# A change to a kernel

A Trainium2 kernel in Tile. Each change is traced through the code before it is run; then its result is given, and at the end why.

## The inputs

From the reference program:

~~~python
D_MODEL = 1024
BATCH = 1
SEQ = 512
DEPTH = 1
CTX_LEN = 256
GRID_W = 64
D_FOURIER = D_MODEL // 2
FOURIER_GROUPS = 4
FOURIER_GROUP_DIM = D_FOURIER // FOURIER_GROUPS
D_REC = D_MODEL - D_FOURIER
REC_HEADS = 4
REC_HEAD_DIM = D_REC // REC_HEADS
CHUNK = 64
SUB_CHUNK = 16
N_EXPERTS = 16
EC_CAPACITY_FACTOR = 2
D_EXPERT = 2816
NORM_EPS = 1e-6
D_IN = D_FOURIER + 5 * D_REC
N_ADA = 6
kernel_name = "hybrid_fnet_hgrn2_ec_moe_dit"
_drawn_inputs = setup_inputs
def setup_inputs(seed: int = 0) -> dict:
    key = jax.random.key(seed)
    ks = jax.random.split(key, 20)
    nrm = lambda k, shape, s: jax.random.normal(k, shape, jnp.float32) * s
    D = D_MODEL
    return {
        "x": nrm(ks[0], (BATCH, SEQ, D), 1.0),
        "c": nrm(ks[1], (BATCH, D), 1.0),
        "ctx": nrm(ks[2], (BATCH, CTX_LEN, D), 1.0),
        "c_ctx": nrm(ks[3], (D,), 1.0),
        "w_ada": nrm(ks[4], (DEPTH, D, N_ADA * D), 0.5 * D ** -0.5),
        "b_ada": nrm(ks[5], (DEPTH, N_ADA * D), 0.01),
        "g_mix": 1.0 + nrm(ks[6], (DEPTH, D), 0.02),
        "w_in": nrm(ks[7], (DEPTH, D, D_IN), D ** -0.5),
        "w_fourier": nrm(ks[8], (DEPTH, FOURIER_GROUPS, FOURIER_GROUP_DIM, FOURIER_GROUP_DIM), FOURIER_GROUP_DIM ** -0.5),
        "lb_logits": nrm(ks[9], (DEPTH + 1, 2, D_REC), 0.5),
        "g_rec": 1.0 + nrm(ks[10], (DEPTH, D_REC), 0.02),
        "w_out": nrm(ks[11], (DEPTH, D, D), D ** -0.5),
        "g_ffn": 1.0 + nrm(ks[12], (DEPTH, D), 0.02),
        "w_router": nrm(ks[13], (DEPTH, D, N_EXPERTS), D ** -0.5),
        "w_exp_gate": nrm(ks[14], (DEPTH, N_EXPERTS, D, D_EXPERT), D ** -0.5),
        "w_exp_up": nrm(ks[15], (DEPTH, N_EXPERTS, D, D_EXPERT), D ** -0.5),
        "w_exp_down": nrm(ks[16], (DEPTH, N_EXPERTS, D_EXPERT, D), D_EXPERT ** -0.5),
        "g_final": 1.0 + nrm(ks[17], (D,), 0.02),
    }
def setup_inputs(seed=0):
    import zlib
    import numpy as np
    out = dict(_drawn_inputs(seed))
    spreads = {}
    factors = {'ctx': 8.0,
     'c_ctx': 8.0,
     'b_ada': 5.599,
     'g_mix': 8.0,
     'lb_logits': 8.0,
     'g_rec': 8.0,
     'g_ffn': 8.0,
     'g_final': 2.871}
    for name, (base, spread) in spreads.items():
        noise = np.random.default_rng([zlib.crc32(name.encode()), seed]).standard_normal(out[name].shape)
        drawn = base * np.exp(spread * noise) if base else spread * noise
        out[name] = __import__('jax').numpy.asarray(drawn.astype(out[name].dtype))
    for name, factor in factors.items():
        out[name] = (out[name] * factor).astype(out[name].dtype)
    return out
~~~

## The kernel

This version passes the check below. Parts that the changes do not touch are left out, as marked.

~~~python
from contextlib import ExitStack
import numpy as np
import concourse.bass as bass
from concourse import mybir
from concourse._compat import with_exitstack
from concourse.masks import make_identity
F32 = mybir.dt.float32
F32R = mybir.dt.float32r
BF16 = mybir.dt.bfloat16
I32 = mybir.dt.int32
AF = mybir.ActivationFunctionType
ALU = mybir.AluOpType
AX = mybir.AxisListType
PSUM = bass.MemoryType.PSUM
P = 128
S = 512
CT = 256
D = 1024
NK = D // P
NH = 4
NE = 16
CAP = 64
DE = 2816
HALF = DE // 2
EPS = 1e-6
NROW = HALF // P
NSLOT_L = 7
NSLOT_R = 6
ADA_AT = (1, 4)
ADA_END = 5
TURN_AT = (6, 7)
CTX_NORM = (2, 0)
CTX_TURN = ((2, 4), (3, 0), (3, 1), (3, 3))
CTX_MOD = ((3, 0), (3, 1), (3, 3), (3, 4))
WARM = (44, 0, 4, 0, 0, 6, 12)
TURN = 3.0
TURN1 = 1.3
INIT_AT = 4
CTXF = 3
C_COND = 0
C_BADA = 16
C_GMIX = 64
C_GFFN = 72
C_GREC = 80
C_LB = 84
C_GFIN = 100
C_VEC = 108
C_WR = 0
C_WF = 128
C_MAT = 640
K_CC = 0
K_SC = 128
K_MASK = 256
K_IOTA = 448
K_TRI = 512
K_ALL = 640
NPOS = S // 2 + 1
NEV = S // 4 + 1
def raw(ap, offset, dims):
    return bass.AP(ap.tensor, ap.offset + offset, [list(ap.ap[0])] + [list(d) for d in dims])
@with_exitstack
def hybrid_kernel(ctx: ExitStack, tc, x, ctxt, small, const, pos, w_ada, b_ada, w_in, w_out,
                  wg, wu, wd, out):
    nc = tc.nc
    nv, ns, ng, nt = nc.vector, nc.scalar, nc.gpsimd, nc.tensor
    ALL = slice(None)
    EN = mybir.EngineType
    front = ExitStack()
    ps = ctx.enter_context(tc.tile_pool(name="ps", bufs=1, space=PSUM))
    NB = {"acc": 4, "c": 2, "m": 1, "z": 1}
    def bank(tag, name):
        return ps.tile([P, 512], F32, tag=tag, bufs=NB[tag], name=name)
    pz = ctx.enter_context(tc.tile_pool(name="pz", bufs=1, side="left"))
    pk = tc.alloc_tile_pool(name="pk", bufs=1, side="left")
    p1b = tc.alloc_tile_pool(name="p1b", bufs=1, side="left")
    wst = tc.alloc_tile_pool(name="wst", bufs=1, side="right")
    hl = tc.alloc_tile_pool(name="hl", bufs=1, side="right")
    pc = tc.alloc_tile_pool(name="pc", bufs=1, side="left")
    sm = hl.tile([P, C_VEC], F32, name="sm")
    ns.dma_start(sm, small[:, :C_VEC])
    smm = hl.tile([P, C_MAT], F32, name="smm")
    cst = hl.tile([P, K_ALL], F32, name="cst")
    ident = pz.tile([P, P], F32, name="ident")
    make_identity(nc, ident)
    ones = pz.tile([P, 32], F32, name="ones")
    ng.memset(ones, 1.0)
    mhalf = pz.tile([P, 8], F32, name="mhalf")
    ng.memset(mhalf, -0.5)
    gt2b = pz.tile([P, 512], F32, name="gt2b")
    mask = cst[:, K_MASK:K_MASK + 192].rearrange("p (l t) -> p l t", l=6).bitcast(I32)
    one = ones[:, 0:1]
    def rms_scale(r_out, ss, n, width):
        nv.tensor_scalar(r_out, ss, 1.0 / width, EPS, op0=ALU.mult, op1=ALU.add)
        ng.tensor_tensor(r_out, r_out, mhalf[:, :n], op=ALU.pow)
    xlat = pk.tile([P, 4, D], F32, tag="rows", name="xlat")
    xctx = p1b.tile([P, 2, D], F32, tag="u", name="xctx")
    RB, SB = 4, 4
    def raw_tile(name):
        return wst.tile([P, 2, 512], F32, tag="raw", bufs=RB, name=name)
    def load_seg(col, kk, name):
        w = raw_tile(name)
        nc.sync.dma_start(w, w_in[kk * 256:(kk + 1) * 256, col:col + 512]
                          .rearrange("(a p) f -> p a f", p=P))
        return w
    def split_tile(w, name, low=None):
        wh = wst.tile([P, 2, 512], F32R, tag="wh", bufs=SB, name=f"{name}h")
        wl = wst.tile([P, 2, 512], F32R, tag="wl", bufs=SB, name=f"{name}l")
        ns.copy(wh, w)
        (low or nv).tensor_tensor(wl, w, wh.bitcast(F32), op=ALU.subtract)
        return wh, wl
    def mm3(o, a, b, start, stop):
        nt.matmul(o, lhsT=a[0], rhs=b[0], start=start, stop=False)
        nt.matmul(o, lhsT=a[1], rhs=b[0], start=False, stop=False)
        nt.matmul(o, lhsT=a[0], rhs=b[1], start=False, stop=stop)
    def pick(pair, sl):
        return (pair[0][sl], pair[1][sl])
# ... lines 117 to 119 left out
    lb = pz.tile([P, 2, NH], F32, name="lb")
    omlb = pz.tile([P, 2, NH], F32, name="omlb")
    lbt = pz.tile([P, 2, 8], F32, name="lbt")
    lbm = pz.tile([P, 8], F32, name="lbm")
    cs = hl.tile([P, NK, 32], F32, name="cs")
    ng.memset(cs, 0.0)
    cond = sm[:, C_COND:C_COND + 16].rearrange("p (k r) -> p k r", r=2)
    csig = pz.tile([P, NK, 2], F32, name="csig")
    bada = sm[:, C_BADA:C_BADA + 48]
    def ada_mm(acc, k, j, w, n):
        nt.matmul(acc[32 * j:32 * j + 32, :n], lhsT=cs[:, k, :], rhs=w,
                  start=(k == 0), stop=(k == NK - 1), tile_position=(0, 32 * j))
    a1 = pz.tile([P, 2, NK], F32, name="a1")
    sh1 = pz.tile([P, 2, NK], F32, name="sh1")
    class AdaFirst:
        def __init__(self, n):
            self.n = n
            if n % 2 == 0:
                w = p1b.tile([P, 2, 4, 256], F32, tag="v", name=f"adaw{n}_v")
                self.w = [w[:, 0], w[:, 1]] + [pc.tile([P, 4, 256], F32, tag=f"fctx{d}", name=f"adaw{n}_{d}")
                                               for d in range(2)]
            else:
                self.w = [wst.tile([P, 4, 256], F32, tag="wh" if t % 2 else "wl", bufs=SB, name=f"adaw{n}_{t}")
                          for t in range(4)]
            for t in range(4):
                h, a = divmod(t, 2)
                c0 = a * D + n * 256
                for half in range(2):
                    k0 = 4 * half + 2 * h
                    nc.sync.dma_start(self.w[2 * a + half][:, 2 * h:2 * h + 2],
                                      w_ada[k0 * P:(k0 + 2) * P, c0:c0 + 256].rearrange("(b p) d -> p b d", p=P))
        def part(self, t):
            if t == 0:
                self.acc = bank("m" if self.n == 0 else "z", f"adaA{self.n}")
            for b in range(2):
                for j in range(4):
                    k = 2 * t + b + 4 * (j % 2)
                    nt.matmul(self.acc[32 * j:32 * j + 32, :256], lhsT=cs[:, k, :],
                              rhs=self.w[j][:, 2 * t + b, :],
                              start=(t == 0 and b == 0), stop=(t == 1 and b == 1), tile_position=(0, 32 * j))
        def finish(self):
            n = self.n
            hs = slice(2 * n, 2 * n + 2)
            row = pc.tile([P, 256], F32, tag="gcc", bufs=2, name=f"adar{n}")
            nv.tensor_copy(row, self.acc[:, :256])
            tp = bank("m", f"adaT{n}")
            for i in range(2):
                nt.matmul(tp[:, 4 * i:4 * i + 4], lhsT=row[:, i * P:(i + 1) * P],
                          rhs=sel.rearrange("p a r -> p (a r)"), start=True, stop=True)
            src = raw(tp[:], 0, [[1, 2], [2, 2], [4, 2]])
            t = pc.tile([P, 2, 2], F32, tag="adat", bufs=2, name=f"adat{n}")
            nv.tensor_tensor(t, src[:, :, 1], bada[:, 8 + 2 * n:10 + 2 * n][:, None].to_broadcast([P, 2, 2]),
                             op=ALU.add)
            nv.scalar_tensor_tensor(a1[:, :, hs], t, 1.0,
                                    sm[:, C_GMIX:C_GMIX + 8][:, None, hs].to_broadcast([P, 2, 2]),
                                    op0=ALU.add, op1=ALU.mult)
            nv.tensor_tensor(sh1[:, :, hs], src[:, :, 0], bada[:, hs][:, None].to_broadcast([P, 2, 2]),
                             op=ALU.add)
    fq = p1b.tile([P, NH, 3, S], F32, tag="fq", name="xT_")
    xT = fq.rearrange("p h a s -> p (h a s)").rearrange("p (k n) -> p k n", n=S + CT)
    ssq = pz.tile([P, 6], F32, name="ssq")
    rr = pz.tile([P, 6], F32, name="rr")
    def norm_rows(i, rows):
        junk = p1b.tile([P, D], F32, tag="gg", name=f"junk{i}")
        ns.activation(junk, rows, AF.Square, accum_out=ssq[:, i:i + 1])
        rms_scale(rr[:, i:i + 1], ssq[:, i:i + 1], 1, D)
        nv.tensor_scalar(rows, rows, rr[:, i:i + 1], None, op0=ALU.mult)
    def turn_lat(tp, k, i):
        nt.transpose(tp[:, i * P:(i + 1) * P], xlat[:, i, k * P:(k + 1) * P], ident)
    def evict_lat(tp, k):
        (ns.copy if k % 2 else nv.tensor_copy)(xT[:, k, :S], tp)
    def turn_ctx(k):
        tp = bank("c", f"xTc{k}")
        for a in range(2):
            for i in range(2):
                nt.transpose(tp[:, (2 * a + i) * P:(2 * a + i + 1) * P],
                             xctx[:, i, (k + a) * P:(k + a + 1) * P], ident)
        (ns.copy if k % 4 else nv.tensor_copy)(xT[:, k:k + 2, S:], tp.rearrange("p (a n) -> p a n", a=2))
    hlA = hl.tile([P, 2, 4, S], F32R, name="hlA")
    hl2 = tc.alloc_tile_pool(name="hl2", bufs=1, side="right")
    hlB = hl2.tile([P, 2, 4, S], F32R, name="hlB")
    def lat(k, sl=ALL):
        t = hlB if k < 4 else hlA
        return (t[:, 0, k % 4, sl], t[:, 1, k % 4, sl])
    hctx = (pc.tile([P, NK, CT], F32R, name="hctx_h"), pc.tile([P, NK, CT], F32R, name="hctx_l"))
    CTX_LOW = lambda k: ng if k % 2 else nv
    mods = pc.tile([P, 4, S], F32, tag="adaacc", name="mods")
    def modulate(k, r, between=None):
        src = xT[:, k, :S] if r == 0 else xT[:, k, S:]
        hi, lo = lat(k) if r == 0 else pick(hctx, (ALL, k))
        ns.activation(hi, src, AF.Identity, bias=sh1[:, r, k:k + 1], scale=a1[:, r, k:k + 1])
        m = mods[:, k % 4, :S if r == 0 else CT]
        nv.tensor_scalar(m, src, a1[:, r, k:k + 1], sh1[:, r, k:k + 1], op0=ALU.mult, op1=ALU.add)
        if between:
            between()
        (nv if r == 0 else CTX_LOW(k)).tensor_tensor(lo, m, hi.bitcast(F32), op=ALU.subtract)
    class Segment:
        def __init__(self, name, col, rows, with_ctx, low=None):
            self.name, self.col, self.rows, self.with_ctx = name, col, rows, with_ctx
            self.al, self.low = None, low
            self.loaded = {}
            self.parts = {}
            self.ahead, self.follow = False, None
        def split(self, kk, a, high=None, low=None):
            if kk not in self.loaded:
                self.load(kk)
            if a == 0:
                self.parts[kk] = [wst.tile([P, 2, 512], F32R, tag=t, bufs=SB, name=f"{self.name}{kk}{t}")
                                  for t in ("wh", "wl")]
            w, (wh, wl) = self.loaded[kk], self.parts[kk]
            (high or ns.copy)(wh[:, a], w[:, a])
            if low:
                low.tensor_tensor(wl[:, a], w[:, a], wh[:, a].bitcast(F32), op=ALU.subtract)
                return
            ng.tensor_tensor(wl[:, a], w[:, a], wh[:, a].bitcast(F32), op=ALU.subtract)
        def load(self, kk):
            self.loaded[kk] = load_seg(self.col, kk, f"{self.name}{kk}r")
        def units(self, kk):
            if self.al is None:
                self.al = [bank("acc", f"{self.name}_l{i}") for i in range(4)]
                self.ac = [bank("c", f"{self.name}_c{i}") for i in range(2)] if self.with_ctx else []
            if kk in self.parts:
                w2 = self.parts.pop(kk)
            else:
                if kk not in self.loaded:
                    self.load(kk)
                w2 = split_tile(self.loaded.pop(kk), f"{self.name}{kk}", self.low)
            for a in range(2):
                k = 2 * kk + a
                if self.ahead and kk + 1 < 4:
                    self.split(kk + 1, a)
                elif self.ahead and self.follow:
                    self.follow.split(0, a)
                st, sp = k == 0, k == NK - 1
                w = pick(w2, (ALL, a))
                for i in range(4):
                    cb = slice(i * P, (i + 1) * P)
                    if self.rows:
                        mm3(self.al[i], lat(k, cb), w, st, sp)
                    else:
                        mm3(self.al[i], pick(w, (ALL, cb)), lat(k), st, sp)
                    yield
                if self.with_ctx and self.rows:
                    for i in range(2):
                        mm3(self.ac[i], pick(hctx, (ALL, k, slice(i * P, (i + 1) * P))), w, st, sp)
                        yield
                elif self.with_ctx:
                    for i in range(4):
                        cb = slice(i * P, (i + 1) * P)
                        mm3(self.ac[i // 2][:, (i % 2) * CT:(i % 2 + 1) * CT],
                            pick(w, (ALL, cb)), pick(hctx, (ALL, k)),
                            st and i % 2 == 0, sp and i % 2 == 1)
                        if i % 2:
                            yield
        def step(self, kk):
            for _ in self.units(kk):
                pass
    class AdaGroup:
        def __init__(self, g):
            self.g, self.acc = g, None
        def step(self, k):
            g = self.g
            if self.acc is None:
                self.acc = pc.tile([P, 2, D], F32, tag="adaacc", name=f"adaacc{g}")
            w = (adabuf[0][:, 0:2], adabuf[0][:, 2:4], adabuf[1])[k % 3]
            nc.sync.dma_start(w, w_ada[k * P:(k + 1) * P, g * 2048:(g + 1) * 2048]
                              .rearrange("p (a d) -> p a d", a=2))
            for a in range(2):
                if k == 0:
                    nv.tensor_scalar(self.acc[:, a], w[:, a], cs[:, k, :1], None, op0=ALU.mult)
                else:
                    nv.scalar_tensor_tensor(self.acc[:, a], w[:, a], cs[:, k, :1], self.acc[:, a],
                                            op0=ALU.mult, op1=ALU.add)
        def finish(self):
            g = self.g
            brow = pc.tile([P, 512], F32, tag="gcc", bufs=2, name=f"brow{g}")
            ng.memset(brow, 0.0)
            for j in range(4):
                c0 = g * 2048 + j * 512
                ng.dma_start(brow[32 * j:32 * j + 1, :], b_ada[:, c0:c0 + 512])
            row = pc.tile([P, 512], F32, tag="gcc", bufs=2, name=f"adag{g}")
            acc = bank("z", f"ada{g}")
            for j in range(4):
                nt.matmul(acc[32 * j:32 * j + 32], lhsT=ones, rhs=self.acc[:, j // 2, (j % 2) * 512:(j % 2 + 1) * 512],
                          start=True, stop=True, tile_position=(0, 32 * j))
            nv.tensor_tensor(row, acc, brow, op=ALU.add)
            tp = bank("m", f"adagT{g}")
            for i in range(4):
                nt.transpose(tp[:, i * P:(i + 1) * P], row[:, i * P:(i + 1) * P], ident)
            return row, raw(tp[:], 0, [[32, 4], [P, 4]])
    sq = Segment("q", 512, False, False)
    sff = Segment("ff", 1536, False, True, ng)
    sfb = Segment("fb", 2048, False, True, ng)
    sv = Segment("v", 1024, True, True, ng)
    sg = Segment("g", 2560, False, False, ng)
    su = Segment("u", 0, False, False, ng)
    sel = pz.tile([P, 2, 2], F32, name="sel")
    idv = ident.rearrange("p (a b r) -> p a b r", a=2, b=2)
# ... lines 318 to 321 left out
    def active(n):
        for _ in range(n):
            nt.transpose(idle[:, :P], ident, ident)
# ... lines 325 to 329 left out
    for kk in range(2):
        sq.load(kk)
    tps = [bank("acc", f"xTp{k}") for k in range(4)]
    for i in range(4):
        norm_rows(i, xlat[:, i, :])
# ... lines 335 to 373 left out
        for m, _ in enumerate(sq.units(n)):
# ... lines 375 to 395 left out
    fq = p1b.tile([P, NH, 3, S], F32, tag="fq", name="fq")
# ... lines 397 to 399 left out
    v_all = p1b.tile([P, 4, 512], F32, tag="v", name="v")
    v_lat = [v_all[:, i] for i in range(4)]
    s0 = p1b.tile([P, 2, NH, P], F32, name="s0")
    v_ctx = [pc.tile([P, 512], F32, name=f"vc{i}") for i in range(2)]
    fctx = [pc.tile([P, NH, CT], F32, tag=f"fctx{d}", name=f"fctx{d}") for d in range(2)]
    def gates_ctx(d, seg):
        for b in range(2):
            hs = slice(2 * b, 2 * b + 2)
            ns.activation(fctx[d][:, hs, :], seg.ac[b].rearrange("p (h n) -> p h n", h=2), AF.Sigmoid)
            for i in (2 * b, 2 * b + 1):
                nv.tensor_scalar(fctx[d][:, i, :], fctx[d][:, i, :], omlb[:, d, i:i + 1],
                                 lb[:, d, i:i + 1], op0=ALU.mult, op1=ALU.add)
    def gates_lat(d, seg, i):
        ns.activation(fq[:, i, d, :], seg.al[i], AF.Sigmoid)
        nv.tensor_scalar(fq[:, i, d, :], fq[:, i, d, :], omlb[:, d, i:i + 1], lb[:, d, i:i + 1],
                         op0=ALU.mult, op1=ALU.add)
    zero = pc.tile([P, CT], F32, name="zero")
    ng.memset(zero, 0.0)
    def ctx_states(d):
        gs = []
        for b in range(2):
            g = pc.tile([P, 2, CT], F32, tag="gcc", bufs=2, name=f"gcc{d}_{b}")
            ng.memset(g[:, :, CT - 1:CT] if d == 0 else g[:, :, 0:1], 1.0)
            for a in range(2):
                f = fctx[d][:, 2 * b + a, :]
                o, i_ = (g[:, a, CT - 2::-1], f[:, CT - 1:0:-1]) if d == 0 else (g[:, a, 1:], f[:, :CT - 1])
                nv.tensor_tensor_scan(o, i_, zero[:, :CT - 1], 1.0, ALU.mult, ALU.add)
            nv.scalar_tensor_tensor(g, fctx[d][:, 2 * b:2 * b + 2, :], -1.0, g, op0=ALU.add, op1=ALU.mult)
            gs.append(g)
        yield
        for b in range(2):
            tp = bank("m", f"kcT{d}_{b}")
            for a in range(2):
                for n in range(2):
                    nt.transpose(tp[:, (2 * a + n) * P:(2 * a + n + 1) * P], gs[b][:, a, n * P:(n + 1) * P], ident)
            kt = pc.tile([P, 4, P], F32, tag="kct", name=f"kct{d}_{b}")
            ns.copy(kt.rearrange("p a b -> p (a b)"), tp)
            yield
            so = bank("z", f"s0p{d}_{b}")
            for a in range(2):
                h = 2 * b + a
                for n in range(2):
                    nt.matmul(so[:, a * P:(a + 1) * P], lhsT=kt[:, 2 * a + n, :],
                              rhs=v_ctx[n][:, h * P:(h + 1) * P], start=(n == 0), stop=(n == 1))
            ns.activation(s0[:, d, 2 * b:2 * b + 2, :], so[:, :2 * P].rearrange("p (a e) -> p a e", a=2),
                          AF.Copy, scale=-1.0)
            yield
    adabuf = (pk.tile([P, 4, D], F32, tag="rows", name="adabuf0"),
              p1b.tile([P, 2, D], F32, tag="gg", name="adabuf1"))
    ag1, ag2 = AdaGroup(1), AdaGroup(2)
    for kk in range(4):
        sv.step(kk)
        ag1.step(2 * kk)
        ag1.step(2 * kk + 1)
    for i in range(4):
        ns.copy(v_lat[i], sv.al[i])
    for i in range(2):
        ns.copy(v_ctx[i], sv.ac[i])
    gt1b = hl.tile([P, D], F32, name="gt1b")
    arow1, atp = ag1.finish()
    sh2 = pz.tile([P, NK], F32, name="sh2")
    nv.tensor_copy(sh2.rearrange("p (j i) -> p j i", j=2), atp[:, 2:4, :])
    for j in range(2):
        src = arow1[32 * j:32 * j + 1, :]
        ns.dma_start(gt1b[:, j * 512:(j + 1) * 512],
                     bass.AP(src.tensor, src.offset, [list(src.ap[0]), [0, P], [1, 512]]))
    for kk in range(4):
        sff.step(kk)
        ag2.step(2 * kk)
        ag2.step(2 * kk + 1)
    gates_ctx(0, sff)
    for i in range(NH):
        gates_lat(0, sff, i)
    arow2, atp = ag2.finish()
    a2 = pz.tile([P, NK], F32, name="a2")
    nv.scalar_tensor_tensor(a2.rearrange("p (j i) -> p j i", j=2), atp[:, 0:2, :], 1.0,
                            sm[:, C_GFFN:C_GFFN + 8].rearrange("p (j i) -> p j i", j=2),
                            op0=ALU.add, op1=ALU.mult)
    for j in range(2):
        src = arow2[64 + 32 * j:65 + 32 * j, :]
        ns.dma_start(gt2b[64 * j:64 * j + 64, :],
                     bass.AP(src.tensor, src.offset, [list(src.ap[0]), [0, 64], [1, 512]]))
    cst0 = ctx_states(0)
    next(cst0)
    for kk in range(4):
        for n, _ in enumerate(sfb.units(kk)):
            if kk > 0 and n % 8 == 4:
                next(cst0, None)
    for _ in cst0:
        pass
    for i in range(2):
        gates_lat(1, sfb, i)
    gates_ctx(1, sfb)
    for i in range(2, NH):
        gates_lat(1, sfb, i)
    class Filler:
        def __init__(self):
            self.q = []
            self.due = []
            self.new = []
        def add(self, name, gen):
            self.q.append((name, gen))
        def post(self, fn):
            self.new.append(fn)
        def flush(self):
            for fn in self.due:
                fn()
            self.due, self.new = self.new, []
        def take(self, n):
            c = 0.0
            while n > 0 and self.q:
                try:
                    c = next(self.q[0][1]) or 0.65
                    self.flush()
                    n -= 1
                except StopIteration:
                    self.q.pop(0)
            if not self.q:
                self.flush()
                self.flush()
            return c
        def until(self, name):
            while any(nm == name for nm, _ in self.q):
                self.take(1)
    sg.ahead = su.ahead = True
    sg.follow = su
    for a in range(2):
        sg.split(0, a)
    gg = p1b.tile([P, NH, S], F32, tag="gg", name="gg")
    front.enter_context(tc.manual_schedule(engines={EN.PE, EN.DVE, EN.Activation, EN.Pool}))
    fill = Filler()
    early = pz.tile([P, 1], F32, name="early")
    ns.activation(early, fq[:, NH - 1, 1, :1], AF.Silu)
    def gate_out(i):
        ns.activation(gg[:, i, :], sg.al[i], AF.Silu)
    def g_units():
        for kk in range(4):
            for n, _ in enumerate(sg.units(kk)):
                if kk == 3 and n >= 4:
                    fill.post(lambda i=n - 4: gate_out(i))
                yield
    fill.add("g", g_units())
    for _ in ctx_states(1):
        fill.take(CTXF)
    pc.release()
    ph = tc.alloc_tile_pool(name="ph", bufs=1, side="left", reuse_waits="tile")
    mr = pk.tile([P, 2, NH, S], F32R, tag="rows", name="mr")
    mrh = [mr[:, 0, h, :] for h in range(NH)]
    mrl = [mr[:, 1, h, :] for h in range(NH)]
    HEADS = {}
    INIT = {}
    def head_init(h):
        f, q = fq[:, h, 0:2, :], fq[:, h, 2, :]
        X = ph.tile([P, 4, S], F32, tag="X", bufs=2, name=f"X{h}")
        kms = {}
        def merge(B, g):
            if g == 0:
                kms[B] = ph.tile([P, S], F32, tag="km", bufs=2, name=f"km{h}_{B}")
            ns.copy(kms[B].rearrange("p (n g b) -> p n g b", g=2, b=B)[:, :, g, :],
                    X[:, 3 * g, :].rearrange("p (n g b) -> p n g b", g=2, b=B)[:, :, g, :])
        ks = ph.tile([P, S], F32, tag="ks", bufs=1, name=f"ks{h}")
        Ts = [f]
        n = S // 2
        while n >= 4:
            Ts.append(ph.tile([P, 2, n], F32, tag=f"T{S // n}", bufs=1 if n >= S // 8 else 2, name=f"T{h}_{S // n}"))
            n //= 2
        def decay(i):
            v = Ts[i].rearrange("p s (n g) -> p s n g", g=2)
            (ng if i < 3 else nv).tensor_tensor(Ts[i + 1], v[:, :, :, 0], v[:, :, :, 1], op=ALU.mult)
# ... lines 569 to 582 left out
    def head_scores(h):
        X, ks, kms, merge, Ts, decay = INIT.pop(h)
        f, q = fq[:, h, 0:2, :], fq[:, h, 2, :]
        at = ph.tile([P, 4, P], F32, tag="at", bufs=2, name=f"at{h}")
        dg = ph.tile([P, 4, 32], F32, tag="dg", bufs=2, name=f"dg{h}")
        def quads(l, kf, qf):
            b = bank("c", f"sc{h}_{l}")
            for c in range(4):
                for qd in range(4):
                    t0 = c * P + qd * 32
                    nt.matmul(b[32 * qd:32 * qd + 32, 32 * c:32 * c + 32],
                              lhsT=kf(t0), rhs=qf(t0), start=True, stop=True,
                              tile_position=(0, 32 * qd))
            return b[:, :P].rearrange("p (c t) -> p c t", c=4)
        def take_scores(l, sc):
            if l == 1:
                ns.copy(dg, sc)
            else:
                nv.copy_predicated(dg, mask[:, l][:, None, :].to_broadcast([P, 4, 32]), sc)
        B = 1
        l = 1
        while B < P:
# ... lines 605 to 622 left out
            XA = X[:, 0:2, :].rearrange("p s (n g b) -> p s n g b", g=2, b=B)[:, :, :, 0, :]
            XB = X[:, 2:4, :].rearrange("p s (n g b) -> p s n g b", g=2, b=B)[:, :, :, 1, :]
# ... lines 625 to 650 left out
    def head_out(h):
        X, T, at = HEADS.pop(h)
        hc = slice(h * P, (h + 1) * P)
        st = ph.tile([P, 2, 3, P], F32, tag="st", name=f"st{h}")
        order = ((0, 1, 2), (3, 2, 1))
        kts = []
        def turn_keys(d):
            tp = bank("mz"[d], f"ktp{h}_{d}")
            for i, c in enumerate(order[d]):
                nt.transpose(tp[:, i * P:(i + 1) * P], X[:, 3 * d, c * P:(c + 1) * P], ident)
            kt = ph.tile([P, 3, P], F32, tag="kt", bufs=2, name=f"kt{h}_{d}")
            kts.append(kt)
            fill.post(lambda: ns.copy(kt.rearrange("p a b -> p (a b)"), tp[:, :384]))
        def states(d):
            dp = bank("mz"[d], f"dS{h}_{d}")
            for i, c in enumerate(order[d]):
                nt.matmul(dp[:, i * P:(i + 1) * P], lhsT=kts[d][:, i, :], rhs=v_lat[c][:, hc],
                          start=True, stop=True)
            def update():
                for i, c in enumerate(order[d]):
                    prev = s0[:, d, h, :] if i == 0 else st[:, d, i - 1, :]
                    nv.scalar_tensor_tensor(st[:, d, i, :], prev, T[:, d, c:c + 1],
                                            dp[:, i * P:(i + 1) * P], op0=ALU.mult, op1=ALU.add)
            fill.post(update)
        for d in range(2):
            turn_keys(d)
# ... lines 677 to 681 left out
        for c in range(4):
# ... lines 683 to 685 left out
            sb = s0[:, 1, h, :] if c == 3 else st[:, 1, 2 - c, :]
            nt.matmul(oc, lhsT=at[:, c, :], rhs=v_lat[c][:, hc], start=True, stop=False)
            nt.matmul(oc, lhsT=X[:, 2, tk], rhs=sf, start=False, stop=False)
            nt.matmul(oc, lhsT=X[:, 1, tk], rhs=sb, start=False, stop=True)
            if c == 1:
                yield
        y = ph.tile([P, 4, P], F32, tag="y", name=f"y{h}")
        ss = ph.tile([P, 4], F32, tag="oss", name=f"oss{h}")
        rh = ph.tile([P, 4], F32, tag="orr", name=f"orr{h}")
        tmp = ph.tile([P, S], F32, tag="ytmp", name=f"ytmp{h}")
        def squares():
            for c in range(4):
                ns.activation(y[:, c, :], op[:, c * P:(c + 1) * P], AF.Square, accum_out=ss[:, c:c + 1])
        def scaled():
            for c in range(4):
                ns.activation(y[:, c, :], op[:, c * P:(c + 1) * P], AF.Copy, scale=rh[:, c:c + 1])
        def gated():
            nv.scalar_tensor_tensor(tmp, op, sm[:, C_GREC + h:C_GREC + h + 1], gg[:, h, :],
                                    op0=ALU.mult, op1=ALU.mult)
        fill.post(squares)
        yield
        rms_scale(rh, ss, 4, P)
        fill.post(scaled)
        yield
        for c in range(4):
            nt.transpose(op[:, c * P:(c + 1) * P], y[:, c, :], ident)
        fill.post(gated)
        yield
        fill.post(lambda: ns.copy(mrh[h], tmp))
        yield
        (nv if h == NH - 1 else ng).tensor_tensor(mrl[h], tmp, mrh[h].bitcast(F32), op=ALU.subtract)
        yield
    raws, wos = {}, {}
    def load_out(k):
        raws[k] = raw_tile(f"wo{k}r")
        nc.sync.dma_start(raws[k].rearrange("p a f -> p (a f)"), w_out[k * P:(k + 1) * P, :])
    def gate_cols(k, a, eng):
        eng.tensor_tensor(raws[k][:, a], raws[k][:, a], gt1b[:, a * 512:(a + 1) * 512], op=ALU.mult)
    def split_high(k, a):
        if a == 0:
            wos[k] = [wst.tile([P, 2, 512], F32R, tag=t, bufs=SB, name=f"wo{k}{t}") for t in ("wh", "wl")]
        ns.copy(wos[k][0][:, a], raws[k][:, a])
    def split_low(k, a, eng):
        wh, wl = wos[k]
        eng.tensor_tensor(wl[:, a], raws[k][:, a], wh[:, a].bitcast(F32), op=ALU.subtract)
# ... lines 731 to 733 left out
    def out_mm(i, k, hf):
        mm3(oacc[i][hf], pick(mix[k], (ALL, slice(i * P, (i + 1) * P))), pick(wos[k], (ALL, hf)),
            k == 0, k == NK - 1)
    FT = {}
    H = S // 2
    def after_u():
        u_sb = p1b.tile([P, NH, S], F32, tag="u", name="u_sb")
        def wo_step(k, n):
            if n in (0, 2):
                gate_cols(k, n // 2, nv if k < 3 else ng)
            elif n in (3, 5):
                split_high(k, n // 4)
            elif n in (4, 6):
                split_low(k, n // 6, ng)
        for kk in range(4):
            for n, _ in enumerate(su.units(kk)):
                if kk == 3 and n >= 4:
                    fill.post(lambda i=n - 4: ns.copy(u_sb[:, i, :], su.al[i]))
                if kk == 2 and n == 0:
                    hl2.release()
                    FT["pt"] = pt = tc.alloc_tile_pool(name="pt", bufs=1, side="right", reuse_waits="tile")
                    ptab = pt.tile([P, 2, 2, NPOS], F32, name="ptab")
# ... lines 756 to 761 left out
        ab = pt.tile([P, 2, 512], F32, name="ab")
        folds, fts, rs, o = {}, {}, {}, {}
        def prep(a):
            pb = bank("acc", f"abp{a}")
            nt.matmul(pb, lhsT=cst[:, K_CC + a * P:K_CC + (a + 1) * P], rhs=smm[:, C_WF:C_WF + 512],
                      start=True, stop=True)
            fill.post(lambda: ns.copy(ab[:, a, :], pb))
        def fold(g, eng):
            u = u_sb[:, g, :]
            fe = pt.tile([P, H], F32, tag="fe", bufs=2, name=f"fe{g}")
            be = pt.tile([P, 2], F32, tag="be", bufs=4, name=f"be{g}")
            ng.memset(fe[:, 0:1], 0.0)
            eng.tensor_tensor(fe[:, 1:], u[:, 1:H], u[:, S - 1:H:-1], op=ALU.add)
            eng.tensor_tensor(u[:, S - 1:H:-1], u[:, 1:H], u[:, S - 1:H:-1], op=ALU.subtract)
            eng.tensor_tensor(be[:, 0:1], u[:, 0:1], u[:, H:H + 1], op=ALU.add)
            eng.tensor_tensor(be[:, 1:2], u[:, 0:1], u[:, H:H + 1], op=ALU.subtract)
            folds[g] = fe, be
        def turned(g):
            fe, u = folds[g][0], u_sb[:, g, :]
            tp = bank("acc", f"fdT{g}")
            for a, src in enumerate((fe[:, :P], fe[:, P:], u[:, H:H + P], u[:, H + P:])):
                nt.transpose(tp[:, a * P:(a + 1) * P], src, ident)
            fts[g] = pt.tile([P, 4, P], F32, tag="fdt", bufs=2, name=f"fdt{g}")
            fill.post(lambda: ns.copy(fts[g].rearrange("p a b -> p (a b)"), tp))
        def positions(g):
            ft, be = fts[g], folds[g][1]
            rs[g] = r = pt.tile([P, 2, NPOS], F32, tag="pq", bufs=2, name=f"pq{g}")
# ... lines 789 to 795 left out
            def evict():
                ns.activation(r[:, 0, :NEV], pps[0][:, :NEV], AF.Identity, bias=be[:, 0:1])
                ns.activation(r[:, 0, NEV:], pps[0][:, NEV:NPOS], AF.Identity, bias=be[:, 1:2])
                ns.copy(r[:, 1, :], pps[1][:, :NPOS])
            fill.post(evict)
        def channels(g):
            o[g] = []
            for a in (1, 0):
                pp = bank("acc", f"fo{g}_{a}")
                nt.matmul(pp[:, :NPOS], lhsT=ab[:, a, g * P:(g + 1) * P], rhs=rs[g][:, a, :],
                          start=True, stop=True)
                o[g].append(pp)
            fill.post(lambda: ns.copy(rs[g][:, 1, :], o[g][0][:, :NPOS]))
            fill.post(lambda: out_rows(g))
        def out_rows(g):
            oc, bs = o[g][1], rs[g][:, 1, :]
            tmp = fts[g].rearrange("p a b -> p (a b)")
            nv.tensor_tensor(tmp[:, 0:H + 1:2], oc[:, :NEV], bs[:, :NEV], op=ALU.subtract)
            nv.tensor_tensor(tmp[:, 1:H:2], oc[:, NEV:NPOS], bs[:, NEV:NPOS], op=ALU.subtract)
            nv.tensor_tensor(tmp[:, S - 2:H:-2], oc[:, 1:NEV - 1], bs[:, 1:NEV - 1], op=ALU.add)
            nv.tensor_tensor(tmp[:, S - 1:H:-2], oc[:, NEV:NPOS], bs[:, NEV:NPOS], op=ALU.add)
        def out_split(g, low):
            tmp = fts[g].rearrange("p a b -> p (a b)")
            if low:
                ng.tensor_tensor(mf[:, 1, g, :], tmp, mf[:, 0, g, :].bitcast(F32), op=ALU.subtract)
            else:
                ns.copy(mf[:, 0, g, :], tmp)
        def out(i, k):
            for hf in range(2):
                out_mm(i, k, hf)
                yield 0.65
# ... lines 827 to 832 left out
        for g in (0, 2):
# ... lines 834 to 840 left out
            if g == 0:
                fill.post(lambda: fold(2, nv))
                fill.post(lambda: wo_step(3, 3))
                fill.post(lambda: wo_step(3, 5))
            yield -1.7
            positions(g + 1)
            if g == 0:
                fill.post(lambda: fold(3, ng))
                fill.post(lambda: wo_step(3, 4))
            yield -1.7
            channels(g)
            if g == 0:
                fill.post(lambda: wo_step(3, 6))
            yield -0.85
            channels(g + 1)
            fill.post(lambda g=g: out_split(g, False))
            yield 0.85
            yield 0
            fill.post(lambda g=g: out_split(g, True))
            fill.post(lambda g=g: out_split(g + 1, False))
            yield 0
            fill.post(lambda g=g: out_split(g + 1, True))
            yield -0.1
        for i in range(2):
            oacc[i] = [bank("acc", f"op{i}_{hf}") for hf in range(2)]
        for k in range(4):
            for i in range(2):
                yield from out(i, k)
    fill.add("u", after_u())
    def all_scores():
        for h in range(NH):
            scores = head_scores(h)
            while True:
                for _ in range(2):
                    fill.flush()
                if next(scores, 0) == 0:
                    break
                yield
            OUTS.append(Steps(head_out(h), (0.65, 1.3, 1.3, 1.3, 0, 0.43)))
    class Steps:
        def __init__(self, gen, costs=()):
            self.gen, self.costs, self.n = gen, costs, 0
        def cost(self):
            return self.costs[self.n] if self.n < len(self.costs) else 0
        def step(self):
            self.n += 1
            return next(self.gen, self) is not self
    OUTS, INITS = [], []
    def step_all():
        for lst in (OUTS, INITS):
            for g in list(lst):
                if not g.step():
                    lst.remove(g)
    PE = [0.0]
    def fill_to(t, n=99):
        while PE[0] < t and fill.q and n:
            n -= 1
            c = fill.take(1)
            PE[0] += abs(c)
            if c < 0:
                break
    for _ in head_init(0):
        fill.take(1)
    for n, _ in enumerate(all_scores()):
        PE[0] += 1.1 if n % 7 == 2 else 0.55
        if n % 7 == INIT_AT and n < 21:
            INITS.append(Steps(head_init(n // 7 + 1)))
        for g in OUTS:
# ... lines 909 to 914 left out
        for _ in range(2):
# ... lines 916 to 934 left out
    px = tc.alloc_tile_pool(name="px", bufs=1, side="left", reuse_waits="tile")
    acc_x = px.tile([P, 4, D], F32, name="acc_x")
    wl_pool = tc.alloc_tile_pool(name="wl", bufs=1, side="left", reuse_waits="tile")
# ... lines 938 to 948 left out
    pq = tc.alloc_tile_pool(name="pq", bufs=1, side="right")
    w2 = pq.tile([P, NK, NE], F32, name="w2")
    nv.tensor_tensor(w2, wr, a2[:, :, None].to_broadcast([P, NK, NE]), op=ALU.mult)
    aff = pz.tile([P, 4, NE], F32, name="aff")
    posm = pz.tile([P, 4, NE], F32, name="posm")
    rr2 = pz.tile([P, 4], F32, name="rr2")
    ss2 = pz.tile([P, 4], F32, name="ss2")
    mx = pz.tile([P, 4], F32, name="mx")
    sme = pz.tile([P, 4], F32, name="sme")
    b16 = pz.tile([P, NE], F32, name="b16")
    tri = pq.tile([P, 2, P], BF16, name="tri")
    nv.tensor_copy(tri[:, 0, :], cst[:, K_TRI:K_TRI + P])
    ng.memset(tri[:, 1, :], 1.0)
    iota = pz.tile([P, CAP], F32, name="iota")
    nv.tensor_copy(iota, cst[:, K_IOTA:K_IOTA + CAP])
    gcol = pz.tile([P, NK], F32, name="gcol")
    nv.tensor_copy(gcol, sm[:, C_GFIN:C_GFIN + NK])
    sh2r = pq.tile([P, NK, P], F32, tag="x2t", bufs=2, name="sh2r")
    ng.tensor_copy(sh2r, sh2[:, :, None].to_broadcast([P, NK, P]))
    cand = [pq.tile([NE, (CAP if i else 0) + P], F32, name=f"cand{i}") for i in range(4)]
    junk2 = pq.tile([P, D], F32, name="junk2")
    ssh = pq.tile([P, 4, 2], F32, name="ssh")
    x2ts = {}
    def finish(i, hf):
        for k in range(4, NK, 2):
            for kk in (k, k + 1):
                out_mm(i, kk, hf)
            if k + 2 < NK:
                yield
        hs = slice(hf * 512, (hf + 1) * 512)
        nv.tensor_tensor(acc_x[:, i, hs], oacc[i][hf], acc_x[:, i, hs], op=ALU.add)
        ns.activation(junk2[:, hs], acc_x[:, i, hs], AF.Square, accum_out=ssh[:, i, hf:hf + 1])
        yield
    def turn_rows(i, hf):
        if hf == 0:
            x2ts[i] = pq.tile([P, NK, P], F32, tag="x2t", bufs=2, name=f"x2t{i}")
        tp = bank("acc" if i < 3 else "c", f"x2tp{i}_{hf}")
        for a in range(4):
            k = 4 * hf + a
            nt.transpose(tp[:, a * P:(a + 1) * P], acc_x[:, i, k * P:(k + 1) * P], ident)
        (nv.tensor_copy if hf and i == 3 else ns.copy)(x2ts[i][:, 4 * hf:4 * hf + 4].rearrange("p a n -> p (a n)"), tp)
    def scale(i):
        r = rr2[:, i:i + 1]
        nv.tensor_scalar(r, ssh[:, i, 0:1], ssh[:, i, 1:2], 1.0 / D, op0=ALU.add, op1=ALU.mult)
        nv.tensor_scalar(r, r, EPS, None, op0=ALU.add)
        ng.tensor_tensor(r, r, mhalf[:, :1], op=ALU.pow)
    def logits(i):
        lp = bank("acc", f"lp{i}")
        for k in range(NK):
            nt.matmul(lp[:, :NE], lhsT=x2ts[i][:, k, :], rhs=w2[:, k, :], start=(k == 0), stop=(k == NK - 1))
        af = aff[:, i, :]
        nv.scalar_tensor_tensor(af, lp[:, :NE], rr2[:, i:i + 1], b16, op0=ALU.mult, op1=ALU.add)
        nv.tensor_reduce(mx[:, i:i + 1], af, axis=AX.X, op=ALU.max, negate=True)
        ns.activation(af, af, AF.Exp, bias=mx[:, i:i + 1], accum_out=sme[:, i:i + 1])
        nv.reciprocal(sme[:, i:i + 1], sme[:, i:i + 1])
        nv.tensor_scalar(af, af, sme[:, i:i + 1], None, op0=ALU.mult)
    def aff_rows(i):
        tp = bank("acc", f"affT{i}")
        nt.transpose(tp[:NE, :P], aff[:, i, :], ident)
        nv.tensor_copy(cand[i][:, CAP if i else 0:], tp[:NE, :P])
    m8 = pq.tile([NE, CAP // 8, 8], F32, name="m8")
    def top(n):
        for r in range(CAP // 8):
            o = cand[n + 1][:, 8 * r:8 * r + 8] if n < 3 else m8[:, r]
            nv.max(o, cand[n])
            if n < 3 or r < CAP // 8 - 1:
                nv.match_replace(cand[n], o, cand[n], -1.0)
    def router_shift():
        bp = bank("acc", "b16p")
        for k in range(NK):
            nt.matmul(bp[:, :NE], lhsT=sh2r[:, k, :], rhs=wr[:, k, :], start=(k == 0), stop=(k == NK - 1))
        ns.copy(b16, bp[:, :NE])
# ... lines 1021 to 1041 left out
    xn = pk.tile([P, 4, D], F32, tag="rows", name="xn")
# ... lines 1043 to 1050 left out
    ge = pq.tile([P, 4, NE], F32, name="ge")
    tied = pq.tile([P, 4, 2, NE], BF16, name="tied")
# ... lines 1053 to 1061 left out
    need = pq.tile([P, NE], F32, name="need")
    tie = pq.tile([P, 4, NE], F32, name="tie")
# ... lines 1064 to 1074 left out
    wr_pool = tc.alloc_tile_pool(name="wr", bufs=1, side="right", reuse_waits="tile")
    nslot = NSLOT_L + NSLOT_R
    cnt = [0]
    def slot(name):
        i = cnt[0] % nslot
        cnt[0] += 1
        return (wl_pool if i < NSLOT_L else wr_pool).tile([P, DE], F32, tag=f"w{i}", name=name)
    ahead = {}
    def load_slot(src, name):
        if name in ahead:
            return ahead.pop(name)
        t = slot(name)
        nc.sync.dma_start(t, src)
        return t
# ... lines 1089 to 1091 left out
    pe = tc.alloc_tile_pool(name="pe", bufs=1, side="right", reuse_waits="tile")
    CH = ((0, 512), (512, 512), (1024, 384))
    def gather(xst, oh, e, k):
        if e == 0:
            gather.gp, o = bank("c", f"gp{e}_{k}"), 0
        else:
            if k % 4 == 0:
                gather.gp = bank("m", f"gp{e}_{k}")
            o = (k % 4) * P
        for i in range(4):
            nt.matmul(gather.gp[:, o:o + P], lhsT=xn[:, i, k * P:(k + 1) * P],
                      rhs=oh[:, i].rearrange("p a j -> p (a j)"), start=(i == 0), stop=(i == 3))
        ns.activation(xst[:, k].rearrange("p a j -> p (a j)"), gather.gp[:, o:o + P], AF.Identity,
                      bias=sh2[:, k:k + 1], scale=a2[:, k:k + 1])
    xst = None
    for e in range(NE):
        fresh = e % 2 == 0
        if fresh:
            oh = pe.tile([P, 4, 2, CAP], F32, tag="oh", name=f"oh{e}")
# ... lines 1111 to 1113 left out
            xst = pe.tile([P, NK, 2, CAP], F32, tag="xst", name=f"xst{e}")
            if e > 0:
                for k in range(NK):
                    gather(xst, oh, e, k)
        def up(w, name, first=False):
            b = [bank("acc", f"{name}{e}_{i}") for i in range(3)]
            if first:
# ... lines 1121 to 1131 left out
        hid = pe.tile([P, HALF], F32, tag="hid", name=f"hid{e}")
# ... lines 1133 to 1137 left out
        ohg = pe.tile([P, 4, 2, CAP], F32, tag="ohg", name=f"ohg{e}")
# ... lines 1139 to 1145 left out
        oht = pe.tile([P, S], F32, tag="oht", name=f"oht{e}")
# ... lines 1147 to 1150 left out
        hidT = pe.tile([P, NROW, P], F32, tag="hidT", name=f"hidT{e}")
# ... lines 1152 to 1177 left out
        ye = pe.tile([P, 512], F32, tag="ye", name=f"ye{e}")
# ... lines 1179 to 1187 left out
    gt2f = pe.tile([P, D], F32, tag="xst", name="gt2f")
# ... lines 1189 to 1192 left out
    gfin = pe.tile([P, HALF], F32, tag="hid", name="gfin")
# ... lines 1194 to 1198 left out
    ssf = pe.tile([P, 4, 5], F32, name="ssf")
    rf = pe.tile([P, 4], F32, name="rf")
    junkf = pe.tile([P, S], F32, tag="ohg", name="junkf")
    wdq = wd[NE - 1].rearrange("(h p r) d -> p h r d", h=2, p=P)
    BLOCKS = ((0, 256), (256, 256), (512, 256), (768, 128), (896, 128))
# ... lines 1204 to 1219 left out
    def combine_last(n, db):
# ... lines 1221 to 1223 left out
        ye = pe.tile([P, 256], F32, tag="ye", name=f"yq{n}")
# ... lines 1225 to 1258 left out
        for _ in part:
# ... lines 1260 to 1292 left out
def kernel(**inputs):
# ... lines 1294 to 1319 left out
    for name, v in ins.items():
        v = np.ascontiguousarray(v)
        arrays[f"in_{name}_dram"] = v
        args.append(nc.dram_tensor(f"in_{name}_dram", v.shape, mybir.dt.from_np(v.dtype),
                                   kind="ExternalInput").ap())
    args.append(nc.dram_tensor("out_0_dram", (S, D), F32, kind="ExternalOutput").ap())
# ... lines 1326 to 1330 left out
~~~

## The check

Each version is built for the chip and then run in the instruction-level simulator with its race detector on. The run must end, and the outputs must be finite and agree with the reference within bounds. A version can fail by a data race, a semaphore race, a deadlock, NaN or inf, wrong values, a read of memory that it has not written, or a refusal by the build. The simulator fills memory that was never written with NaN and refuses most reads of bytes that still belong to an earlier tile. Tile gives a tile its slot at its first write; tiles of one tag take their slots in the order in which the code first writes them, while other ready work may be reordered; a deadlock over slots is found when the kernel is built.

## Change 1, to the kernel above

~~~diff
--- before.py
+++ after.py
@@ -214,8 +214,9 @@
             between()
         (nv if r == 0 else CTX_LOW(k)).tensor_tensor(lo, m, hi.bitcast(F32), op=ALU.subtract)
     class Segment:
-        def __init__(self, name, col, rows, with_ctx, low=None):
+        def __init__(self, name, col, rows, with_ctx, low=None, with_lat=True):
             self.name, self.col, self.rows, self.with_ctx = name, col, rows, with_ctx
+            self.with_lat = with_lat
             self.al, self.low = None, low
             self.loaded = {}
             self.parts = {}
@@ -236,7 +237,7 @@
             self.loaded[kk] = load_seg(self.col, kk, f"{self.name}{kk}r")
         def units(self, kk):
             if self.al is None:
-                self.al = [bank("acc", f"{self.name}_l{i}") for i in range(4)]
+                self.al = [bank("acc", f"{self.name}_l{i}") for i in range(4)] if self.with_lat else []
                 self.ac = [bank("c", f"{self.name}_c{i}") for i in range(2)] if self.with_ctx else []
             if kk in self.parts:
                 w2 = self.parts.pop(kk)
@@ -252,7 +253,7 @@
                     self.follow.split(0, a)
                 st, sp = k == 0, k == NK - 1
                 w = pick(w2, (ALL, a))
-                for i in range(4):
+                for i in range(4 if self.with_lat else 0):
                     cb = slice(i * P, (i + 1) * P)
                     if self.rows:
                         mm3(self.al[i], lat(k, cb), w, st, sp)
@@ -310,7 +311,8 @@
     sq = Segment("q", 512, False, False)
     sff = Segment("ff", 1536, False, True, ng)
     sfb = Segment("fb", 2048, False, True, ng)
-    sv = Segment("v", 1024, True, True, ng)
+    svc = Segment("vc", 1024, True, True, ng, with_lat=False)
+    sv = Segment("v", 1024, True, False, ng)
     sg = Segment("g", 2560, False, False, ng)
     su = Segment("u", 0, False, False, ng)
     sel = pz.tile([P, 2, 2], F32, name="sel")
@@ -448,13 +450,14 @@
               p1b.tile([P, 2, D], F32, tag="gg", name="adabuf1"))
     ag1, ag2 = AdaGroup(1), AdaGroup(2)
     for kk in range(4):
-        sv.step(kk)
-        ag1.step(2 * kk)
-        ag1.step(2 * kk + 1)
-    for i in range(4):
-        ns.copy(v_lat[i], sv.al[i])
+        svc.step(kk)
+        ag1.step(kk)
     for i in range(2):
-        ns.copy(v_ctx[i], sv.ac[i])
+        ns.copy(v_ctx[i], svc.ac[i])
+    for kk in range(2):
+        sff.step(kk)
+        ag1.step(4 + 2 * kk)
+        ag1.step(5 + 2 * kk)
     gt1b = hl.tile([P, D], F32, name="gt1b")
     arow1, atp = ag1.finish()
     sh2 = pz.tile([P, NK], F32, name="sh2")
@@ -463,13 +466,23 @@
         src = arow1[32 * j:32 * j + 1, :]
         ns.dma_start(gt1b[:, j * 512:(j + 1) * 512],
                      bass.AP(src.tensor, src.offset, [list(src.ap[0]), [0, P], [1, 512]]))
-    for kk in range(4):
+    for kk in range(2, 4):
         sff.step(kk)
-        ag2.step(2 * kk)
-        ag2.step(2 * kk + 1)
+        ag2.step(kk - 2)
     gates_ctx(0, sff)
     for i in range(NH):
         gates_lat(0, sff, i)
+    cst0 = ctx_states(0)
+    next(cst0)
+    for kk in range(4):
+        for n, _ in enumerate(sfb.units(kk)):
+            if kk > 0 and n % 8 == 4:
+                next(cst0, None)
+        if kk < 3:
+            ag2.step(2 + 2 * kk)
+            ag2.step(3 + 2 * kk)
+    for _ in cst0:
+        pass
     arow2, atp = ag2.finish()
     a2 = pz.tile([P, NK], F32, name="a2")
     nv.scalar_tensor_tensor(a2.rearrange("p (j i) -> p j i", j=2), atp[:, 0:2, :], 1.0,
@@ -479,14 +492,6 @@
         src = arow2[64 + 32 * j:65 + 32 * j, :]
         ns.dma_start(gt2b[64 * j:64 * j + 64, :],
                      bass.AP(src.tensor, src.offset, [list(src.ap[0]), [0, 64], [1, 512]]))
-    cst0 = ctx_states(0)
-    next(cst0)
-    for kk in range(4):
-        for n, _ in enumerate(sfb.units(kk)):
-            if kk > 0 and n % 8 == 4:
-                next(cst0, None)
-    for _ in cst0:
-        pass
     for i in range(2):
         gates_lat(1, sfb, i)
     gates_ctx(1, sfb)
@@ -521,10 +526,10 @@
         def until(self, name):
             while any(nm == name for nm, _ in self.q):
                 self.take(1)
-    sg.ahead = su.ahead = True
-    sg.follow = su
+    sv.ahead = sg.ahead = su.ahead = True
+    sv.follow, sg.follow = sg, su
     for a in range(2):
-        sg.split(0, a)
+        sv.split(0, a)
     gg = p1b.tile([P, NH, S], F32, tag="gg", name="gg")
     front.enter_context(tc.manual_schedule(engines={EN.PE, EN.DVE, EN.Activation, EN.Pool}))
     fill = Filler()
@@ -538,6 +543,13 @@
                 if kk == 3 and n >= 4:
                     fill.post(lambda i=n - 4: gate_out(i))
                 yield
+    def v_units():
+        for kk in range(4):
+            for n, _ in enumerate(sv.units(kk)):
+                if kk == 3 and n >= 4:
+                    fill.post(lambda i=n - 4: ns.copy(v_lat[i], sv.al[i]))
+                yield
+    fill.add("v", v_units())
     fill.add("g", g_units())
     for _ in ctx_states(1):
         fill.take(CTXF)
@@ -876,6 +888,7 @@
                 if next(scores, 0) == 0:
                     break
                 yield
+            fill.until("v")
             OUTS.append(Steps(head_out(h), (0.65, 1.3, 1.3, 1.3, 0, 0.43)))
     class Steps:
         def __init__(self, gen, costs=()):
~~~

### Trace

1. The hunks in order.
- `Segment.__init__`: new flag `with_lat`.
- `units`: no "acc" banks when `with_lat` is false, and the latent loop runs zero times.
- `sv` splits into `svc` (context only, two "c" banks) and `sv` (latent only, four "acc" banks), both at column 1024.
- First loop: `svc.step(0..3)` with `ag1.step(0..3)`; `v_ctx` copied from `svc.ac`; `sff.step(0..1)` with `ag1.step(4..7)`. The `v_lat` copies are removed.
- `sff.step(2..3)` with `ag2.step(0..1)`. The `cst0`/`sfb` block moves ahead of `ag2.finish()` and carries `ag2.step(2..7)`. Tags "gcc", "m", "z", "adaacc", "rows", "gg".
- The look-ahead chain becomes sv, sg, su; `sv.split(0, a)` replaces `sg.split(0, a)`. Tags "raw", "wh", "wl".
- New `v_units` queued before "g"; `fill.until("v")` before each `head_out`.

2. Ada steps. `ag1` gets k = 0,1,2,3, then 4,5 and 6,7. `ag2` gets 0,1, then 2,3 / 4,5 / 6,7. All eight, ascending, and k = 0 initialises `acc`. `adabuf` rotates by `k % 3` inside two fixed tiles with tracked dependencies. "adaacc" has one slot: `mods`, `adaacc1`, `adaacc2`; `adaacc1` is last read in `ag1.finish()`, which precedes `ag2.step(0)`. No cycle.

3. "c" banks (2 slots). `vc_c0`, `vc_c1` are read by `ns.copy(v_ctx[i], svc.ac[i])` before `sff.step(0)` writes `ff_c0`, `ff_c1`. Those are read by `gates_ctx(0, sff)` before `sfb`. The `svc` matmuls use `st` at k = 0 and `sp` at k = 7 on a whole bank each. This closes.

4. "gcc" tag (2 slots) in the new order: `brow1`, `adag1`, `gcc0_0`, `gcc0_1`, `brow2`, `adag2`, `gcc1_0`, `gcc1_1`. `gcc0_0` needs `brow1` freed (read by the add in finish 1). `gcc0_1` needs `adag1` freed (transposes and the two `gt1b` DMAs, all earlier). `brow2` and `adag2` need the `kcT0_*` transposes, which are all emitted by the end of `for _ in cst0`. `gcc1_*` need `arow2`'s DMAs, written before them. "m": `adagT1` (read into `sh2`), `kcT0_0`, `kcT0_1`, `adagT2` (read into `a2`), `kcT1_0`. "z": `ada1`, `s0p0_0`, `s0p0_1`, `ada2`. Each is read before the next is written.

5. Split chain. `sv.units(0)` pops parts 0 and splits 1 ahead; at kk = 3 it calls `sg.split(0, a)`, so `sg.parts[0]` exists when "g" starts. In the `sv` and `sg` units at most two "wh"/"wl" pairs are live out of `SB = 4`. `svc` reloads the same columns under other names; no pool grows.

6. `v_lat` writes. `sv` has no context part, so 8 yields per kk; at kk = 3, n = 4..7 are k = 7, i = 0..3, the stop matmuls. Each post is flushed in the same take into `due` and emitted one take later. The last copy is posted at take 32; `until("v")` ends with a `take(1)` that pops "v" and runs the next generator, whose `flush` emits it. So `v_lat` is written before `head_out(0)` is created. The "v" slot's earlier tenants (`adaw0_v`, `adaw2_v`) are long done. The first g unit writes `g_l0`, needing `v_l0`, copied at take 30; `v_l3` is copied at take 33, before `g_l3` at take 36.

7. Question: is `gg` written before `gated` reads it? The reader is `nv.scalar_tensor_tensor(tmp, op, ..., gg[:, h, :], ...)`. The writer is `gate_out(i)`, posted at g's kk = 3, n = 4 + i. Before the change g was first in the queue: `gate_out(0)` was posted at take 29 and emitted at take 30. Now 32 v units stand ahead: it is posted at take 32 + 29 = 61 and emitted at take 62. Only `until("v")` was added; nothing drains "g".

8. Counting takes. `ctx_states(1)` yields 5 times, times `CTXF = 3`: 15 takes. `head_init(0)` adds one per yield; its yields are left out. The scores loop has about 7 steps per head (`n % 7`); its pacing lines (909 to 934) are left out. The printed constants `TURN = 3.0`, PE increments of 0.55 or 1.1 and a default unit cost of 0.65 suggest about three to four takes per step, about 25 for head 0. That puts the queue near take 45 when `head_out(0)` is appended, and `until("v")` guarantees only 33.

9. `head_out(0)` then advances one step per scores step. Its cost list has six entries, and `gated` is posted several yields after the output matmuls: squares, scaled, transposes, gated. That is roughly nine or ten steps. At two to four takes per step, 17 further takes would be spent in five to nine steps. The estimate places `gate_out(0)` close to, and probably before, `gated(0)`; for h = 1..3 the margin is a further seven steps each. The order is not closed by a printed line. If it fails, the DVE reads `gg` while its slot still holds `adabuf1`.

10. Knock-on for "u". `after_u` starts 32 takes later. It calls `hl2.release()` at kk = 2 of `su`, after `sv` and `sg` have finished with `lat(k)`, by queue order; `su` at kk = 2, 3 uses `hlA` only. Its end calls `out(i, k)` for k = 0..3, which read `mix[k]`; a later start cannot put these ahead of their writers. The `load_out` loads of k = 0..3 share "raw" (4 slots) and come inside `after_u`, so their order relative to `su` is unchanged.

11. PSUM under the manual schedule. `head_scores` uses "c", `head_out` uses "m", "z" and an `op` bank whose tag is left out. "c" is free after `gates_ctx(1, sfb)`. If `op` were "acc", it would meet four live accumulators in the passing code too, since `su` holds all four there during the heads, so the printed lines show no new cycle. `v_l0..3` wait for `gates_lat(1, sfb, i)`, written before the manual region.

12. Tag "rows": `mr` follows `adabuf0`, last read at `ag2.step(7)`, well before `mrh` is written. Tag "gg": `gg` follows `adabuf1`, last read at `ag2.step(5)`. `pc.release()` follows `ctx_states(1)`; `sv` no longer touches `hctx`, so the release strands no reader. `ns.copy` from PSUM to SBUF in fp32 is legal for ScalarE.

13. Weighing. Slots, banks and step indices close on printed lines. `v_lat` is closed by `fill.until("v")` with the flush in its last take. The riskiest access is the read of `gg[:, 0, :]` in `gated`, whose writer slipped from take 30 to take 62; the count puts the writer narrowly first, resting on pacing that is left out. No fault is certain. The forecast is a pass, with a read of stale `gg` bytes as the likeliest failure.

Verdict before the run: it passes the check (chance of passing: 62 in 100).

### Result

The version read memory that it had not written, or went out of bounds.

~~~text
RuntimeError: Attempt to read data for sbuf tensor gg_1339 (id: 134) accessed memory that's potentially conflicting with
  - adabuf1_651 (line 450, id: 81)
~~~

## Trying a fix

Steps 7 to 9 and 13 found it. gg_1339 (id 134) is what `gated` reads; adabuf1_651 (id 81) is the "gg" slot's earlier tenant, still there because `gate_out(0)` moved to take 62. The repair must drain "g" before `head_out`, which drains "v" too.

~~~diff
--- before.py
+++ after.py
@@ -889,5 +889,5 @@
                     break
                 yield
-            fill.until("v")
+            fill.until("g")
             OUTS.append(Steps(head_out(h), (0.65, 1.3, 1.3, 1.3, 0, 0.43)))
     class Steps:
~~~

The queue is first in, first out, so draining "g" also drains "v". The take that pops "g" runs the first u unit and flushes `gate_out(3)`, so all of `gg` is written before any `gated`. The bank order stays v, g, u. The remaining risk is that "u" starts later than in the passing kernel and the left-out pacing or tail lines may depend on its progress; they likely drain the queue. Chance of passing: 80 in 100.

The patched version passed the check.

The pass confirms that a drain of "g" ahead of each `head_out` removes the stale read; it was not run on a chip. This cures the fault but orders more than needed: "must drain "g" before `head_out`" is too strong, since the only printed reader of `gg` is `gated`, several yields later. The "g" units can no longer be emitted between those early steps. "They likely drain the queue" guesses at left-out lines.

## Why change 1 failed

`Filler` decides emission order, and dependencies follow it: a read emitted before its writer gets no wait on it. That rule comes from the code and the message. Before the change "g" stood first in the queue, so `gate_out(0)` was emitted early enough under that pacing; no printed drain protected it. The only printed reader is `gated`; the message does not name the head.

On a chip (not run) the product would use leftover `w_ada` rows instead of the gate, so the output would be wrong.

The trace in hindsight. Step 7 found the fault: "Only `until("v")` was added; nothing drains "g"." Its counts of 30 and 62 hold as latest points; the `fill.flush()` calls in `all_scores` can emit a posted write right after takes 29 and 61. Step 9 went wrong: "The estimate places `gate_out(0)` close to, and probably before, `gated(0)`", while admitting "The order is not closed by a printed line." It assumed "two to four takes per step" without a printed line. Step 8's rate came from `TURN = 3.0`, whose use is not printed, and the targets `t` passed to `fill_to` are not printed either. "Roughly nine or ten steps" was likewise a guess. Step 13 then rested a pass on that estimate. The printed code showed a guard added for `v_lat` and none for `gg`; with the writer 32 takes later, that left the order of the `gg` write and its read unproved.

Step 12 holds: `adabuf1` serves `k % 3 == 2`, so its last read at `ag2.step(5)` is right.

To carry over. When a new generator is queued ahead of another in a filler queue, list every tile that the delayed generator writes, directly or through posted callbacks, and show from the code that each write is emitted before its readers; a drain such as `fill.until` is one way to ensure it. An estimate of pacing does not close that order.
